# A change to a kernel

A Trainium2 kernel in Tile. Each change is traced through the code before it is run; then its result is given, and at the end why.

## The inputs

From the reference program:

~~~python
D_MODEL = 1024
BATCH = 1
SEQ = 512
DEPTH = 2
CTX_LEN = 256
GRID_W = 64
RWKV_HEADS = 8
RWKV_HEAD_DIM = 64
RWKV_W = RWKV_HEADS * RWKV_HEAD_DIM
DECAY_LORA = 64
ICLR_LORA = 64
GATE_LORA = 128
RWKV_COLS = 3 * RWKV_W + DECAY_LORA + ICLR_LORA + GATE_LORA
N_DIR = 2
DIFF_HEADS = 8
DIFF_HEAD_DIM = 32
DIFF_V_DIM = 2 * DIFF_HEAD_DIM
DIFF_QK = DIFF_HEADS * 2 * DIFF_HEAD_DIM
DIFF_W = DIFF_HEADS * DIFF_V_DIM
DIFF_COLS = 2 * DIFF_QK + DIFF_W
IN_COLS = RWKV_COLS + DIFF_COLS
MIX_W = RWKV_W + DIFF_W
D_FF = 4 * D_MODEL
Q_BLOCK = 128
ROPE_BASE = 10000.0
NORM_EPS = 1e-6
LNX_EPS = 64e-5
SUBLN_EPS = 1e-5
kernel_name = "hybrid_rwkv7_diffattn_dit"
_drawn_inputs = setup_inputs
def setup_inputs(seed: int = 0) -> dict:
    key = jax.random.key(seed)
    ks = jax.random.split(key, 32)
    f32 = jnp.float32
    D = D_MODEL
    nrm = lambda k, shape, s: jax.random.normal(k, shape, f32) * s
    return {
        "x": nrm(ks[0], (BATCH, SEQ, D), 1.0),
        "c": nrm(ks[1], (BATCH, D), 1.0),
        "ctx": nrm(ks[2], (BATCH, CTX_LEN, D), 1.0),
        "c_ctx": nrm(ks[3], (D,), 1.0),
        "ada_w": nrm(ks[4], (DEPTH, D, 6 * D), 0.5 * D ** -0.5),
        "ada_b": nrm(ks[5], (DEPTH, 6 * D), 0.02),
        "g_pre_mix": 1.0 + nrm(ks[6], (DEPTH, D), 0.02),
        "g_post_mix": 1.0 + nrm(ks[7], (DEPTH, D), 0.02),
        "g_pre_mlp": 1.0 + nrm(ks[8], (DEPTH, D), 0.02),
        "g_post_mlp": 1.0 + nrm(ks[9], (DEPTH, D), 0.02),
        "w_in": nrm(ks[10], (DEPTH, D, IN_COLS), D ** -0.5),
        "shift_mu": jax.random.uniform(ks[11], (DEPTH, RWKV_COLS), f32),
        "k_k": 0.85 + nrm(ks[12], (DEPTH, RWKV_W), 0.02),
        "k_a": 1.0 + nrm(ks[13], (DEPTH, RWKV_W), 0.02),
        "w0": jax.random.uniform(ks[14], (DEPTH, N_DIR, RWKV_W), f32, -3.0, 0.0),
        "w_b": nrm(ks[15], (DEPTH, N_DIR, DECAY_LORA, RWKV_W), 0.1),
        "a0": nrm(ks[16], (DEPTH, N_DIR, RWKV_W), 0.1),
        "a_b": nrm(ks[17], (DEPTH, N_DIR, ICLR_LORA, RWKV_W), 0.1),
        "g_b": nrm(ks[18], (DEPTH, GATE_LORA, RWKV_W), GATE_LORA ** -0.5),
        "r_k": nrm(ks[19], (DEPTH, RWKV_HEADS, RWKV_HEAD_DIM), 0.1),
        "lnx_g": 1.0 + nrm(ks[20], (DEPTH, RWKV_W), 0.02),
        "lnx_b": nrm(ks[21], (DEPTH, RWKV_W), 0.02),
        "lam_q1": nrm(ks[22], (DEPTH, DIFF_HEAD_DIM), 0.1),
        "lam_k1": nrm(ks[23], (DEPTH, DIFF_HEAD_DIM), 0.1),
        "lam_q2": nrm(ks[24], (DEPTH, DIFF_HEAD_DIM), 0.1),
        "lam_k2": nrm(ks[25], (DEPTH, DIFF_HEAD_DIM), 0.1),
        "subln_g": 1.0 + nrm(ks[26], (DEPTH, DIFF_V_DIM), 0.02),
        "w_out": nrm(ks[27], (DEPTH, MIX_W, D), MIX_W ** -0.5),
        "w_ff1": nrm(ks[28], (DEPTH, D, D_FF), D ** -0.5),
        "w_ff2": nrm(ks[29], (DEPTH, D_FF, D), D_FF ** -0.5),
    }
def setup_inputs(seed=0):
    import zlib
    import numpy as np
    out = dict(_drawn_inputs(seed))
    spreads = {}
    factors = {'g_pre_mix': 5.218,
     'g_post_mix': 6.535,
     'g_pre_mlp': 6.364,
     'g_post_mlp': 6.776,
     'k_k': 64.0,
     'k_a': 37.324,
     'a0': 5.614,
     'lnx_g': 64.0,
     'lnx_b': 64.0,
     'lam_q1': 8.0,
     'lam_k1': 8.0,
     'lam_q2': 46.644,
     'lam_k2': 23.642,
     'subln_g': 61.444}
    for name, (base, spread) in spreads.items():
        noise = np.random.default_rng([zlib.crc32(name.encode()), seed]).standard_normal(out[name].shape)
        drawn = base * np.exp(spread * noise) if base else spread * noise
        out[name] = jnp.asarray(drawn.astype(out[name].dtype))
    for name, factor in factors.items():
        out[name] = (out[name] * factor).astype(out[name].dtype)
    return out
~~~

## The kernel

This version passes the check below. Parts that the changes do not touch are left out, as marked.

~~~python
import math
from contextlib import ExitStack
from itertools import islice
import numpy as np
import concourse.bass as bass
import concourse.tile as tile
from concourse import mybir
F32 = mybir.dt.float32
F32R = mybir.dt.float32r
AF = mybir.ActivationFunctionType
ALU = mybir.AluOpType
AX = mybir.AxisListType
PSUM = bass.MemoryType.PSUM
DRAM = bass.MemoryType.DRAM
L = 2
D = 1024
T = 768
# ... lines 18 to 24 left out
POFF = {}
# ... lines 26 to 31 left out
DOFF = {}
# ... lines 33 to 44 left out
def shape_consts():
# ... lines 46 to 54 left out
    sr, tr = np.where(low, s, rev(s)), np.where(left, rev(t), t)
# ... lines 56 to 70 left out
def host_layout(inputs):
    g = {k: np.ascontiguousarray(v) for k, v in inputs.items()}
    A = {}
# ... lines 74 to 91 left out
    P = np.zeros((L, 128, NPC), np.float32)
# ... lines 93 to 114 left out
    def add(self, g):
        self.q.append(g)
# ... lines 117 to 135 left out
class K:
    def __init__(self, tc, I, out, dbg=None, stop=None):
        self.tc, self.nc, self.I, self.out = tc, tc.nc, I, out
# ... lines 139 to 141 left out
    def n(self, s):
        self.uid += 1
        return f"{s}_{self.uid}"
    def pool(self, es, name, bufs, space=None, side=None):
# ... lines 146 to 148 left out
        return es.enter_context(self.tc.tile_pool(name=self.n(name), bufs=bufs, reuse_waits="tile", **kw))
    def run(self):
        with ExitStack() as es:
# ... lines 152 to 155 left out
            self.dr = es.enter_context(self.tc.tile_pool(name="dr", bufs=1, space=DRAM))
# ... lines 157 to 161 left out
    def setup(self):
        nc, I = self.nc, self.I
# ... lines 164 to 168 left out
        self.ident, self.bones, self.hsel, self.mf, self.mb = (C(k) for k, _ in CCOLS)
        self.pw1 = self.cp.tile([128, 1], F32, name="pw")
# ... lines 171 to 174 left out
        nc.scalar.activation(th, cc, AF.Tanh, scale=0.5)
        nc.vector.tensor_scalar(th, th, 0.5, 0.5, ALU.mult, ALU.add)
        self.sc = self.cp.tile([128, 8, 32], F32, name="sc")
        nc.gpsimd.memset(self.sc, 0.0)
        nc.vector.tensor_tensor(self.sc[:, :, 0:2], cc, th, ALU.mult)
        self.pc, self.dc, self.nlam, self.mods = [], [], [], {}
        for l in range(L):
# ... lines 182 to 187 left out
            P, Q = (lambda k: p[:, slice(*POFF[k])]), (lambda k: d[:, slice(*DOFF[k])])
# ... lines 189 to 210 left out
    def Q(self, l, k):
        return self.dc[l][:, slice(*DOFF[k])]
# ... lines 213 to 217 left out
    def ada_half(self, l, ch, hf, ps, tag):
        nc = self.nc
        acc = ps.tile([128, 128], F32, name=self.n("adar"), tag=tag, bufs=1 if tag == "a" else 2)
        for kp in range(4):
            raw = self.raw(self.I["ada_w"][l, ch, hf, kp // 2][:, 2 * (kp % 2):2 * (kp % 2) + 2], [128, 2, 512])
            for k in range(2):
                for g in range(4):
                    nc.tensor.matmul(acc[32 * g:32 * g + 32, :], self.sc[:, 2 * kp + k, :],
                                     raw[:, k, g * 128:g * 128 + 128], start=(kp + k == 0), stop=(kp == 3 and k == 1),
                                     skip_group_check=True)
# ... lines 228 to 230 left out
    def ada_cols(self, l, kind, ps, tag="m"):
# ... lines 232 to 237 left out
        for hf in range(2):
            sl = slice(4 * hf, 4 * hf + 4)
            for s in range(2):
# ... lines 241 to 244 left out
                pt = ps.tile([128, 128], F32, name=self.n("adat"), tag=tag, bufs=1 if tag == "a" else 2)
# ... lines 246 to 256 left out
    def ada_rows(self, l, kind, ps, tag="m"):
# ... lines 258 to 271 left out
    def rstd(self, ss, n, eps, cols):
        nc = self.nc
        m = self.sm.tile([128, cols], F32, name=self.n("ms"), tag="ms")
        nc.vector.tensor_scalar(m, ss, 1.0 / n, eps, ALU.mult, ALU.add)
        r = self.sm.tile([128, cols], F32, name=self.n("rs"), tag="rs")
        nc.gpsimd.tensor_tensor(r, m, self.pw1.to_broadcast([128, cols]), ALU.pow)
        return r
# ... lines 279 to 284 left out
    def split_w(self, src, shape, raws=None, pool=None, tiles=None):
# ... lines 286 to 288 left out
        for i, raw in enumerate(raws or self.halves(src, shape)):
# ... lines 290 to 293 left out
    def mm3(self, out, pairs, step=8, start=True):
# ... lines 295 to 297 left out
        for i, (sh, sl, mh, ml) in enumerate(pairs):
            for j, (a, b) in enumerate(((sh, mh), (sh, ml), (sl, mh))):
                nc.tensor.matmul(out, a, b, start=(start and i == 0 and j == 0),
                                 stop=(i == n - 1 and j == 2), skip_group_check=not start)
# ... lines 302 to 304 left out
    def now(self, gen):
        for _ in gen:
            pass
    def new_hT(self):
        t = {}
        for g in (1, 0):
            for f in "hl":
                t[f, g] = self.hpool.tile([128, 4, T], F32R, name=self.n("h" + f), tag=f"h{f}{g}")
        self.hTg = t
        return [[t[f, k // 4][:, k % 4] for k in range(8)] for f in "hl"]
    def norm(self, x, xn, junk):
        nc = self.nc
        junk = junk()
        ss = self.sm.tile([128, 1], F32, name=self.n("ss"), tag="ss")
        nc.scalar.activation(junk, x, AF.Square, accum_out=ss)
        r = self.rstd(ss, 1024.0, 1e-6, 1)
        nc.vector.tensor_scalar(xn, x, r, None, ALU.mult)
    def norm_T(self, xn, group, mods, hT, pool, ps, toks):
# ... lines 323 to 327 left out
        for kt in range(8):
            pt = ps()
            for j in range(2):
                nc.tensor.transpose(pt[:, j], xn[j][:, kt * 128:kt * 128 + 128], self.ident)
            a, b = Am[:, kt, group:group + 1], Bm[:, kt, group:group + 1]
            h = cut(hh[kt])
            f = pool.tile([128, 2, 128], F32, name=self.n("hf"), tag="hf", bufs=3)
            if kt % 2:
                nc.scalar.activation(f, pt, AF.Identity, scale=a, bias=b)
                nc.gpsimd.tensor_copy(h, f)
            else:
                nc.scalar.activation(h, pt, AF.Identity, scale=a, bias=b)
                nc.vector.tensor_scalar(f, pt, a, b, ALU.mult, ALU.add)
            o = (nc.gpsimd if kt % 2 else nc.vector).tensor_tensor(cut(hl[kt]), f, h.bitcast(F32), ALU.subtract)
        self.normed = o.ins
    def layer(self, l):
        nc, I = self.nc, self.I
        last = l == L - 1
        if l == 0:
# ... lines 347 to 351 left out
            with ExitStack() as es:
# ... lines 353 to 357 left out
                xT = np_.tile([128, 8, T], F32, name="xT", bufs=1)
                gen = self.ada_cols(0, "mix", ps)
                next(gen)
                for i in range(6):
                    x = xp.tile([128, 1024], F32, name=self.n("x"), tag="x")
                    nc.scalar.dma_start(x, self.xsrc[i])
                    junk = np_.tile([128, 1024], F32, name=self.n("junk"), tag="junk", bufs=3)
                    ss = self.sm.tile([128, 1], F32, name=self.n("ss"), tag="ss")
                    nc.scalar.activation(junk, x, AF.Square, accum_out=ss)
                    r = self.rstd(ss, 1024.0, 1e-6, 1)
                    nc.vector.tensor_scalar(junk, x, r, None, ALU.mult)
                    for hf in range(2):
                        pt = ps.tile([128, 4, 128], F32, name=self.n("pt"), tag="pt")
                        for k in range(4):
                            kt = hf * 4 + k
                            nc.tensor.transpose(pt[:, k, :], junk[:, kt * 128:kt * 128 + 128], self.ident)
                        dst = xT[:, hf * 4:hf * 4 + 4, i * 128:i * 128 + 128]
                        if hf == 0:
                            nc.scalar.copy(dst, pt)
                        else:
                            nc.vector.tensor_copy(dst, pt)
                Am, Bm = self.mods[(0, "mix")]
                for q in gen:
                    if q is None:
                        continue
                    for kt in range(4 * q, 4 * q + 4):
                        f = np_.tile([128, T], F32, name=self.n("hf"), tag="hf", bufs=2)
                        for g, sl in ((1, slice(0, 256)), (0, slice(256, 768))):
                            a, b = Am[:, kt, g:g + 1], Bm[:, kt, g:g + 1]
                            nc.scalar.activation(hh[kt][:, sl], xT[:, kt, sl], AF.Identity, scale=a, bias=b)
# ... lines 388 to 390 left out
        if "dhT" in self.dbg and l == self.dbg.get("layer", 0):
            with ExitStack() as es:
                dp = self.pool(es, "dbgp", 2)
                for kt in range(8):
                    f = dp.tile([128, T], F32, name=self.n("df"), tag="df")
                    nc.vector.tensor_tensor(f, self.hT[0][kt].bitcast(F32), self.hT[1][kt].bitcast(F32), ALU.add)
                    nc.sync.dma_start(self.dbg["hT"][kt], f)
        if self.phase_wr(l, last):
# ... lines 399 to 403 left out
        self.phase_o(l, last)
        if self.stop == f"{l}o":
            return
        self.phase_f(l, last)
        if last:
            self.hes.close()
    def phase_wr(self, l, last):
        nc, tc, I = self.nc, self.tc, self.I
        hh, hl = self.hT
        dr = self.dr
        self.zd = dr.tile([17, 128, T], F32, name=f"zd{l}")
        zpos = lambda j: ZI(j // 4, j % 4) if j < 8 else j + 4
        self.gd = dr.tile([4, 128, T], F32, name=f"gd{l}")
        self.vnd = dr.tile([T, 512], F32, name=f"vnd{l}")
        self.od = dr.tile([8, 128, T], F32, name=f"od{l}")
        qd = [[dr.tile([128, T], F32, name=f"qd{l}_{j}_{s}") for s in range(2)] for j in range(8)]
        LAT, CTX, ALL = slice(256, 768), slice(0, 256), slice(0, 768)
        i0 = 2 if last else 0
        esl, esr, esp = ExitStack(), ExitStack(), ExitStack()
        wpw = [self.pool(esl, "wp", 1) for _ in range(2)]
# ... lines 424 to 429 left out
        ep = self.pool(esr, "ep", 2, side="right")
        p1 = self.pool(esr, "p1", 2, PSUM, side="right")
        psc = self.pool(esr, "psc", 2, PSUM, side="right")
        vn = vp.tile([128, 6, 512], F32, name=self.n("vn"))
# ... lines 434 to 443 left out
        def flush():
            while pend:
                pend.pop(0)()
# ... lines 447 to 456 left out
        def big(pairs, n):
            step = 6 if n == 512 else 12
            def products(ps):
                yield from ((1.3 for _ in self.mm3(ps, pairs, step)))
# ... lines 461 to 467 left out
        def run_posts(limit):
            k = 0
            while k < len(posts) and limit > 0:
                if posts[k][0] <= clock[0]:
                    yield from posts.pop(k)[1]()
# ... lines 473 to 475 left out
        def qk_post(j, raw, wc):
            def rot(ps):
                nc.tensor.matmul(ps, perm, raw[:, LAT], start=True, stop=True)
            def evac(ps):
# ... lines 480 to 482 left out
                def split():
                    nc.vector.tensor_tensor(raw[:, LAT], raw[:, LAT], t2, ALU.add)
                    rg = ALL if wc else LAT
                    h = zp.tile([128, T], F32, name=self.n("qh"), tag="zs")
                    lo = zp.tile([128, T], F32, name=self.n("ql"), tag="zr")
# ... lines 488 to 494 left out
        def qk_evac(j, sl, wc, box):
            def evac(ps):
                if not box:
                    box.append(zp.tile([128, T], F32, name=self.n("qraw"), tag="qraw"))
                nc.scalar.activation(box[0][:, sl], ps, AF.Copy, scale=32.0 ** -0.5 if j < 4 else 1.0)
# ... lines 500 to 502 left out
        def sums_post(q, sq, sl):
            def mm(ps):
                nc.tensor.matmul(ps, self.hsel[:, q * 8:q * 8 + 8], sq[:, sl], start=True, stop=True)
            def evac(ps):
                if q == 0 and sl is CTX:
                    sums.append(z1p.tile([8, T], F32, name=self.n("ssum"), tag="ssum"))
# ... lines 509 to 516 left out
        def rnorm_post():
            def mm(ps):
                for i in range(6):
                    nc.tensor.transpose(ps[:, i, :], sums[0][:, i * 128:i * 128 + 128], self.ident[0:8, 0:8])
            def evac(ps):
                rn = self.sm.tile([128, 48], F32, name=self.n("rn"), tag="rn", bufs=1)
                nc.vector.tensor_scalar(rn, ps.rearrange("p a b -> p (a b)"), 1e-24, None, ALU.max)
                nc.gpsimd.tensor_tensor(rn, rn, self.pw1.to_broadcast([128, 48]), ALU.pow)
# ... lines 525 to 530 left out
        def kk_post(q, g, r6, box):
            n3 = 4 if g == 0 else 2
            sl = slice(g * 512, g * 512 + n3 * 128)
            def mm(ps):
                if g == 0:
                    ex = zp.tile([128, 6, 2, 64], F32, name=self.n("ex"), tag="zs")
                    nc.vector.tensor_copy(ex, r6[:, :, 2 * q:2 * q + 2].unsqueeze(3).to_broadcast([128, 6, 2, 64]))
                    kr = zp.tile([128, T], F32, name=self.n("kr"), tag="qraw")
                    nc.sync.dma_start(kr, self.zd[ZI(1, q)])
                    box.extend([ex.rearrange("p i h c -> p (i h c)"), kr])
                for i in range(n3):
                    ti = g * 4 + i
                    nc.tensor.transpose(ps[:, i * 128:i * 128 + 128], box[0][:, ti * 128:ti * 128 + 128], self.ident)
# ... lines 544 to 549 left out
        def vt_post(q, g, zr, box):
            n3 = 4 if g == 0 else 2
            def mm(ps):
                if g == 0:
                    box.append(zp.tile([128, T], F32, name=self.n("vs"), tag="qraw"))
                for i in range(n3):
                    ti = g * 4 + i
                    nc.tensor.transpose(ps[:, i * 128:i * 128 + 128], zr[:, ti * 128:ti * 128 + 128], self.ident)
            def evac(ps):
                vs = box[0]
                nc.scalar.copy(vs[:, g * 512:g * 512 + n3 * 128], ps)
# ... lines 561 to 565 left out
        def gate_post(q, sl, zr, box, rg):
            def mm(ps):
                if sl is LAT:
                    box.append(zp.tile([128, T], F32, name=self.n("gs"), tag="qraw"))
                nc.tensor.matmul(ps, gb[:, q * 128:q * 128 + 128], zr[:, sl], start=True, stop=True)
            def evac(ps):
                nc.scalar.copy(box[0][:, sl], ps)
                if sl is CTX or last:
                    nc.sync.dma_start(self.gd[q, :, rg], box[0][:, rg])
            return lambda: unit([128, sl.stop - sl.start], small(mm, 0.9 if sl is LAT else 0.45), evac)
        def rw_evac(j, sl, wc, box):
            z = zpad
            mu1, muh = self.Q(l, "mu1")[:, j:j + 1], self.Q(l, "muh")[:, j:j + 1]
            o = 1 if sl is CTX else 3
            def evac(ps):
                if not box:
                    box.extend([zp.tile([128, T], F32, name=self.n("zr"), tag="zr"),
                                zp.tile([128, T], F32, name=self.n("zs"), tag="zs")])
                zr, s = box
                a, b = sl.start + o, sl.stop + o
                nc.scalar.copy(z[:, a:b], ps)
                nc.scalar.activation(zr[:, sl], ps, AF.Identity, scale=mu1)
# ... lines 588 to 590 left out
            def finish():
# ... lines 592 to 599 left out
                if 4 <= j < 8:
                    sq = zp.tile([128, T], F32, name=self.n("sq"), tag="zs")
                    nc.scalar.activation(sq, zr, AF.Square, scale=self.P(l, "kk")[:, j - 4:j - 3])
                    for x in (CTX, LAT):
                        posts.append((now, sums_post(j - 4, sq, x)))
# ... lines 605 to 608 left out
                if j == 13:
                    nc.scalar.activation(zr[:, rg], zr[:, rg], AF.Tanh, scale=0.5)
                    nc.vector.tensor_scalar(zr[:, rg], zr[:, rg], 0.5, 0.5, ALU.mult, ALU.add)
                    for q in range(4):
                        b2 = []
                        for x in ((LAT,) if last else (LAT, CTX)):
                            posts.append((now, gate_post(q, x, zr, b2, rg)))
            return evac
        def stream(order):
            loads = (r for p in order for r in self.halves(I["w_in"][l, p], [128, 8, 256]))
            ring = [next(loads) for _ in range(3)]
            def feed():
                for _ in range(2):
                    yield ring.pop(0)
                    ring.extend(islice(loads, 1))
            w = self.split_w(None, [128, 8, 256], feed(), wpw[0])
            for n, p in enumerate(order):
                wh, wl = w
                nxt = lambda: self.split_w(None, [128, 8, 256], feed(), wpw[(n + 1) % 2])
                if p >= 11:
# ... lines 629 to 631 left out
                    elif order[n - 1:n + 1] == [11, 12]:
# ... lines 633 to 636 left out
                    for i, b in turns:
# ... lines 638 to 644 left out
                        yield from unit([128, 256], big([(hh[k][:, tk], hl[k][:, tk], wb[0][:, k, :], wb[1][:, k, :])
                                                         for k in range(8)], 256),
                                        lambda ps, i=i, cs=cs: nc.scalar.copy(vn[:, i, cs], ps))
# ... lines 648 to 650 left out
                else:
                    for c in range(2):
                        cs = slice(c * 128, c * 128 + 128)
                        box = []
                        if p >= 7:
                            j = (p - 7) * 2 + c
                            wc = not (last and p < 9)
                            ev = qk_evac
                        else:
                            j = p * 2 + c
                            wc = not (last and (j < 4 or j == 13))
                            ev = rw_evac
                        for sl in (CTX, LAT) if wc else (LAT,):
                            m = sl.stop - sl.start
                            yield from unit([128, m], big([(wh[:, k, cs], wl[:, k, cs], hh[k][:, sl], hl[k][:, sl])
                                                           for k in range(8)], m), ev(j, sl, wc, box))
                            if c == 0 and sl is LAT and n + 1 < len(order):
                                w = self.split_w(None, [128, 8, 256], feed(), wpw[(n + 1) % 2])
                        clock[0] += 1
                        yield from run_posts(3)
                ended.add(p)
            while posts or pend:
                flush()
                clock[0] += 1
                yield from run_posts(100)
        def stacks(h):
            j, o = h // 2, (h % 2) * 64
            qs = st.tile([128, 2, T], F32R, name=self.n("qs"), tag="qs")
            ks = st.tile([128, 2, T], F32R, name=self.n("ks"), tag="ks")
            rg = LAT if last else ALL
            for b in range(4):
                nc.gpsimd.dma_start(qs[32 * b:32 * b + 32, :, rg],
                                    qd[j][b // 2][o:o + 64, rg].rearrange("(h p) t -> p h t", p=32))
                nc.gpsimd.dma_start(ks[32 * b:32 * b + 32, :, :],
                                    qd[4 + j][b % 2][o:o + 64, :].rearrange("(h p) t -> p h t", p=32))
            return qs, ks
        def stA(h, i, qs, ks):
# ... lines 688 to 694 stand in the diff
                    k1 = min(k0 + 512, nk * 128)
                    nc.tensor.matmul(sc[:, k0:k1], qs[:, br, tk], ks[:, br, k0:k1], start=True, stop=True)
                nm = self.sm.tile([128, 1], F32, name=self.n("nm"), tag="nm")
                nc.vector.tensor_reduce(nm, sc, AX.X, ALU.max, negate=True)
                ee = ep.tile([128, nk * 128], F32, name=self.n("e"), tag=f"e{br}")
                nc.scalar.activation(ee, sc, AF.Exp, bias=nm, accum_out=ls[:, br:br + 1])
                e.append(ee)
# ... lines 702 to 713 stand in the diff
                for k in range(k0, k1):
                    nc.tensor.transpose(pt[:, (k - k0) * 128:(k - k0) * 128 + 128],
                                        e[0][:, k * 128:k * 128 + 128], self.ident)
                if k0 == 0:
# ... lines 718 to 757 stand in the diff
        proj.until(lambda: all(("qk", j) in ended for j in (0, 1, 4, 5)))
        side = Fill()
        R = None
        items = [(h, i) for h in range(8) for i in range(i0, 6)]
        per = FILLS[l]
        sk = {0: stacks(0)}
        sa, sb, sn = [], [], Fill()
        for n in range(len(items) + 2):
            f = lambda: (proj(per) if proj.q else side(1))
            if not proj.q and esl is not None:
                esl.close()
                self.hes.close()
                esl = None
                if self.stop != f"{l}w":
                    R = self.recurrence(l, last, esp, side)
            if n < len(items):
                h, i = items[n]
                if i == i0 and h + 1 < 8:
                    if h == 3:
                        proj.until(lambda: 12 in ended)
                        proj.until(lambda: all(("qk", j) in ended for j in (2, 3, 6, 7)))
# ... lines 779 to 799 stand in the diff
            esl.close()
            self.hes.close()
            if self.stop != f"{l}w":
                R = self.recurrence(l, last, esp, side)
        if l == self.dbg.get("layer", 0):
            if "z" in self.dbg:
                for j in range(13):
                    nc.sync.dma_start(self.dbg["z"][j], self.zd[zpos(j)])
                for j in range(4):
                    nc.sync.dma_start(self.dbg["kk"][j], self.zd[ZI(2, j)])
                    nc.sync.dma_start(self.dbg["gate"][j], self.gd[j])
                    nc.sync.dma_start(self.dbg["odT"][j], self.od[4 + j])
                nc.sync.dma_start(self.dbg["vn"], self.vnd)
        esr.close()
        if R is None:
            return True
        R()
        esp.close()
        return False
    def recurrence(self, l, last, es, side):
        nc, tc, I, dr = self.nc, self.tc, self.I, self.dr
        tp = self.pool(es, "tp", 1)
        iv = self.pool(es, "iv", 1)
        pwp = self.pool(es, "prepw", 1)
        setp = [self.pool(es, "sets", 1) for _ in range(4)]
        one = self.pool(es, "one", 1)
        pms = [self.pool(es, "pmr", 1, PSUM) for _ in range(2)]
        def bank(shape):
            p = pms.pop(0)
            pms.append(p)
            return p.tile(shape, F32, name=self.n("pb"), tag="m")
        late = {}
        wab = pwp.tile([128, 2, 512], F32, name=self.n("wab"))
        nc.sync.dma_start(wab, I["wab"][l].rearrange("d p c -> p d c"))
        ltz = [tp.tile([128, 2, 128], F32, name=self.n("ltz")) for _ in range(2)]
# ... lines 835 to 841 left out
        sc = [one.tile([128, 4, 64], F32, name=self.n("sc")) for _ in range(2)]
# ... lines 843 to 847 left out
        def prep_a(n, d, pp):
            need_y = not (last and n < 2)
# ... lines 850 to 855 left out
            ld = tp.tile([128, 6, 128], F32, name=self.n("ld"), tag="ld", bufs=3)
# ... lines 857 to 859 left out
            for p in range(2):
                cs = slice((pp + p) * 128, (pp + p) * 128 + 128)
                nc.tensor.matmul(pw[:, p, :, :], wab[:, d, cs], lt, start=True, stop=True, skip_group_check=True)
            th = tp.tile([128, 2, 128], F32, name=self.n("th"), tag="th", bufs=2)
            ta = tp.tile([128, 2, 128], F32, name=self.n("ta"), tag="ta", bufs=2)
            q = d * 4 + pp
            for p in range(2):
                nc.scalar.activation(th[:, p, :], pw[:, p, 0, :], AF.Tanh, scale=0.5,
                                     bias=self.Q(l, "w0h")[:, q + p:q + p + 1])
            for p in range(2):
                nc.scalar.activation(ta[:, p, :], pw[:, p, 1, :], AF.Tanh, scale=0.5,
                                     bias=self.Q(l, "a0h")[:, q + p:q + p + 1])
            return ld, th, ta
        def prep_b(n, d, pp, ld, th, ta):
            need_y = not (last and n < 2)
            if pp == 0:
# ... lines 876 to 879 left out
                dcv = one.tile([128, 8], F32, name=self.n("dc"), tag=f"dc{d}", bufs=3)
# ... lines 881 to 892 left out
            sg = tp.tile([128, 4, 65], F32, name=self.n("sg"), tag="sg", bufs=2)
            nc.gpsimd.memset(sg[:, :, 0:1] if d == 0 else sg[:, :, 64:65], 0.0)
            nc.gpsimd.tensor_scalar(sg[:, :, off:off + 64], v4(th), 0.5, 0.5, ALU.mult, ALU.add)
            cs = tp.tile([128, 4, 65], F32, name=self.n("cs"), tag="cs", bufs=2)
# ... lines 897 to 901 left out
            ex = tp.tile([128, 4, 65], F32, name=self.n("ex"), tag="ex", bufs=2)
            nc.scalar.activation(ex, cs, AF.Exp, scale=-EM)
            xi = tp.tile([128, 4, 65], F32, name=self.n("xi"), tag="sg", bufs=2)[:, :, 0:64]
            nc.scalar.activation(xi, cs[:, :, off:off + 64], AF.Exp, scale=EM, bias=self.lh)
            yield
            m1 = th
            for p in range(2):
                nc.scalar.activation(m1[:, p, :], ta[:, p, :], AF.Identity, scale=self.P(l, "ka")[:, pp + p:pp + p + 1],
                                     bias=self.Q(l, "kac")[:, pp + p:pp + p + 1])
            nc.vector.tensor_tensor(m1, m1, k, ALU.mult)
            nc.vector.scalar_tensor_tensor(ta, ta, 1.0, kk, ALU.add, ALU.mult)
            BK = tp.tile([128, 4, 128], F32, name=self.n("BK"), tag="BK", bufs=2)
# ... lines 914 to 920 left out
            for hf in range(2):
                hs = slice(hf * 64, hf * 64 + 64)
                pgt = bank([128, 4, 128])
                for u in range(4):
                    nc.tensor.matmul(pgt[:, u, 0:nn], BK[hs, u, :], KR[hs, 2 * pp + u, 0:nn],
                                     start=True, stop=True, skip_group_check=True)
                nc.vector.tensor_tensor(G[:, us, hf, 0:nn], pgt[:, :, 0:nn],
                                        msk[:, 0:nn].unsqueeze(1).to_broadcast([128, 4, nn]), ALU.mult)
            yield
            pt = bank([128, 512])
            for u in range(4):
                nc.tensor.transpose(pt[:, u * 128:u * 128 + 128], BK[:, u, :], self.ident)
            nc.scalar.copy(BN[:, us, :].rearrange("p u t -> p (u t)"), pt)
# ... lines 934 to 936 left out
        def preps():
            todo = [(n, d, pp) for n in range(6) for d in range(2) for pp in (0, 2)]
            nxt = prep_a(*todo[0])
            for i, it in enumerate(todo):
# ... lines 941 to 964 left out
        def eliminate(N, W, n):
            for t in range(1, 31):
# ... lines 967 to 970 left out
                ve.tensor_tensor(prv, W[:, 0:k, t:t + 1].to_broadcast([128, k, w]),
                                        N[:, t:t + 1, t + 1:32].to_broadcast([128, k, w]), ALU.mult)
# ... lines 973 to 977 left out
        def inv(n):
            N = iv.tile([128, 32, 32], F32, name=self.n("N"), tag="N", bufs=2)
            W = iv.tile([128, 16, 32], F32, name=self.n("W"), tag="W", bufs=2)
# ... lines 981 to 993 left out
            nc.scalar.copy(R, W.rearrange("p s t -> p t s"))
# ... lines 995 to 998 left out
            TT = iv.tile([64, 16, 32], F32, name=self.n("TT"), tag="TT")
# ... lines 1000 to 1011 left out
        def merge(n):
            TT = tts.pop(n)
# ... lines 1014 to 1017 left out
            Z = iv.tile([64, 16, 32], F32, name=self.n("Z"), tag="Z")
            for u in range(16):
                nc.tensor.matmul(zps[e, u, :], Gs[0][a, u, 32:64], TT[a, u, :],
                                 start=True, stop=True, skip_group_check=True)
                nc.tensor.matmul(zps[a, u, :], Gs[1][e, u, 0:32], TT[e, u, :],
                                 start=True, stop=True, skip_group_check=True)
            nc.scalar.copy(Z.rearrange("p u (i r) -> p u r i", r=2), zps.rearrange("p u (r i) -> p u r i", r=2))
            nps = get([64, 16, 32])
            for u in range(16):
                nc.tensor.matmul(nps[a, u, :], Z[e, u, :], Gs[0][e, u, 32:64],
                                 start=True, stop=True, skip_group_check=True)
                nc.tensor.matmul(nps[e, u, :], Z[a, u, :], Gs[1][a, u, 0:32],
                                 start=True, stop=True, skip_group_check=True)
            nc.vector.tensor_copy(Gs[0][a, :, 32:64], nps[a])
            nc.scalar.copy(Gs[1][e, :, 0:32], nps[e])
        def step(n, j):
            need_y = not (last and n < 2)
# ... lines 1035 to 1037 left out
            for d in range(2):
                q = j if d == 0 else 1 - j
                t0 = tau(n, d) * 128 + q * 64
                uv = uvp.tile([128, 8, 64], F32, name=self.n("uv"), tag=f"uv{d}", bufs=2)
# ... lines 1042 to 1045 left out
            for d in range(2):
                s = S[d]
                q = s["q"]
                X = s["X"] = px[d].tile([128, 512], F32, name=self.n("X"), tag=f"X{d}")
                for h in range(8):
                    w = mw if h == 0 else 64
                    nc.tensor.matmul(X[0:w, h * 64:h * 64 + 64], s["G"][64:128, h - h % 2 + q, h % 2, 0:w],
                                     s["uv"][64:128, h, :], start=(h == 0), stop=False, skip_group_check=True)
                for p in range(4):
                    nc.tensor.matmul(X[0:mw, p * 128:p * 128 + 128], s["KR"][:, 2 * p + q, 0:mw], sbd[:, d, p, :],
                                     start=False, stop=False, skip_group_check=True)
                xs = s["xs"] = xsd[d]
                nc.scalar.mul(xs[0:64], X[0:64, :], -1.0)
                yield
            for d in range(2):
                s = S[d]
                up = us[:, d]
                for h in range(8):
                    nc.tensor.matmul(up[(h % 2) * 64:(h % 2) * 64 + 64, h // 2, :], s["G"][:, h - h % 2 + s["q"], h % 2, 0:64],
                                     s["xs"][:, h * 64:h * 64 + 64], start=True, stop=True, skip_group_check=True)
                for hf in range(2):
                    nc.scalar.copy(s["uv"][0:64, hf:8:2, :], up[hf * 64:hf * 64 + 64])
                yield
            if not final:
                for d in range(2):
# ... lines 1071 to 1073 left out
                    for h in range(8):
                        hs = slice((h % 2) * 64, (h % 2) * 64 + 64)
                        nc.tensor.matmul(sp[hs, h // 2, :], s["BN"][:, h - h % 2 + q, hs], s["uv"][:, h, :],
                                         start=True, stop=True, skip_group_check=True)
                    tt = uvp.tile([128, 4, 64], F32, name=self.n("st"), tag="st")
                    nc.vector.tensor_tensor(tt, sp, sc[d], ALU.add)
                    dcv = s["dc"][:, q:8:2].unsqueeze(2).to_broadcast([128, 4, 64])
                    nc.vector.tensor_tensor(sc[d], tt, dcv, ALU.mult)
                    for hf in range(2):
                        hs = slice(hf * 64, hf * 64 + 64)
                        nc.scalar.copy(sbd[hs, d, :, hs], sc[d][hs])
                    yield
            if need_y:
                for d in range(2):
                    s = S[d]
                    X = s["X"]
                    for h in range(8):
                        ks = slice(0, 64 if h == 0 else 128)
                        nc.tensor.matmul(X[64:128, h * 64:h * 64 + 64],
                                         s["G"][ks, h - h % 2 + s["q"], h % 2, 64:128],
                                         s["uv"][ks, h, :], start=False, stop=(h == 7), skip_group_check=True)
                    ti, hp = s["t0"] // 128, (s["t0"] // 64) % 2
                    if ti not in ytiles:
                        ytiles[ti] = [fp.tile([128, 512], F32, name=self.n("Y"), tag="Y", bufs=4), {}]
                    Yt, seen = ytiles[ti]
                    yo = Yt[hp * 64:hp * 64 + 64, :]
                    if hp not in seen:
                        seen[hp] = 1
                        nc.scalar.copy(yo, X[64:128, :])
                    else:
                        seen[hp] = 2
                        nc.vector.tensor_tensor(yo, X[64:128, :], yo, ALU.add)
# ... lines 1106 to 1108 left out
        def finish(ti):
# ... lines 1110 to 1113 left out
            if ti < 2:
                rk = fp.tile([128, 2, 4, 128], F32, name=self.n("frk"), tag="frk")
                v = fp.tile([128, 4, 128], F32, name=self.n("fv"), tag="fv")
                sq = fp.tile([128, 512], F32, name=self.n("ysq"), tag="ysq")
            else:
# ... lines 1119 to 1121 left out
                s = spare.pop(0)
                rk = s[:, 0:1024].rearrange("p (q j t) -> p q j t", q=2, j=4)
                v = s[:, 1024:1536].rearrange("p (j t) -> p j t", j=4)
                sq = s[:, 1536:2048]
# ... lines 1126 to 1130 left out
            s8 = self.sm.tile([128, 8], F32, name=self.n("y8"), tag="y8")
            nc.vector.tensor_reduce(s8, y3, AX.X, ALU.add)
            mn = self.sm.tile([128, 8], F32, name=self.n("mn"), tag="mn")
            nc.vector.tensor_scalar(mn, s8, -1.0 / 64, None, ALU.mult)
            nc.vector.tensor_tensor(y3, y3, mn.unsqueeze(2).to_broadcast([128, 8, 64]), ALU.add)
            nc.scalar.activation(sq, Yt, AF.Square)
            v8 = self.sm.tile([128, 8], F32, name=self.n("v8"), tag="v8")
            nc.vector.tensor_reduce(v8, sq.rearrange("p (h c) -> p h c", h=8), AX.X, ALU.add)
            rs = self.rstd(v8, 64.0, 64e-5, 8)
            nc.vector.tensor_tensor(y3, y3, rs.unsqueeze(2).to_broadcast([128, 8, 64]), ALU.mult)
            yield
            nc.gpsimd.tensor_tensor(r, r, k, ALU.mult)
            nc.gpsimd.tensor_tensor(r, r, self.P(l, "rk").rearrange("p (q c) -> p q c", q=2).unsqueeze(3).to_broadcast([128, 2, 2, 128]), ALU.mult)
# ... lines 1144 to 1149 left out
            pt = bank([128, 4, 128])
            for p in range(4):
                nc.tensor.transpose(pt[:, p, :], Yt[:, p * 128:p * 128 + 128], self.ident)
            o1 = sq.rearrange("p (j t) -> p j t", j=4)
            for p in range(4):
                nc.scalar.activation(o1[:, p, :], pt[:, p, :], AF.Identity, scale=self.P(l, "lng")[:, p:p + 1],
# ... lines 1156 to 1158 left out
            nc.sync.dma_start(self.od[0:4, :, tok].rearrange("j p t -> p j t"), o1)
# ... lines 1160 to 1165 left out
        def rest():
            nonlocal uvp, fp, px, us, xsd
            side.drain()
            setp.extend([self.pool(es, "sets", 1) for _ in range(2)])
            uvp = self.pool(es, "uvp", 2)
            xsd = [uvp.tile([128, 512], F32, name=self.n("xs"), bufs=1) for _ in range(2)]
# ... lines 1172 to 1174 left out
            pg, pa, *px = (self.pool(es, "pg", 1, PSUM) for _ in range(4))
# ... lines 1176 to 1186 left out
            for n in range(6):
# ... lines 1188 to 1190 left out
                elif n < 5:
                    self.now(inv(n + 1))
                for j in range(2):
                    nst = 0
                    for _ in step(n, j):
# ... lines 1196 to 1200 left out
                        for _ in range(4):
# ... lines 1202 to 1205 left out
                while done:
                    work.add(finish(done.pop(0)))
# ... lines 1208 to 1230 left out
    def phase_o(self, l, last):
        nc, tc, I, dr = self.nc, self.tc, self.I, self.dr
        pairs = ([] if last else [(0, 1)]) + [(3, 4), (2, 5)]
        tiles = [i for p in pairs for i in p]
# ... lines 1235 to 1237 left out
        with ExitStack() as es:
            olp = self.pool(es, "ol", 3)
            W = [self.w_tiles([128, 8, 256], self.pool(es, "wp", 1)) for _ in range(4)]
# ... lines 1241 to 1245 left out
            pt = lambda: ppt.tile([128, 2, 128], F32, name=self.n("pt"), tag="pt")
# ... lines 1247 to 1274 left out
                        pv = pm[units % 4].tile([128, 256], F32, name=self.n("po"), tag="po")
# ... lines 1276 to 1291 left out
    def phase_f(self, l, last):
        nc, tc, I, dr = self.nc, self.tc, self.I, self.dr
        hh, hl = self.hT
        hT = self.hTg
        i0 = 2 if last else 0
        groups = ([] if last else [(0, 1)]) + [(3, 4), (2, 5)]
        cut = lambda a, i, j: a.rearrange("p (i t) -> p i t", t=128)[:, i:j + 1:j - i]
        nt = (6 - i0) // 2
        W = nt * 128
        H = [slice((i0 + nt * a) * 128, (i0 + nt * a) * 128 + W) for a in range(2)]
        HS = [slice(0, W), slice(W, 2 * W)]
        add, sub = ALU.add, ALU.subtract
        with ExitStack() as es:
            sp = self.pool(es, "fs", 1)
            sq = [sp.tile([128, 2 * W], F32, name=self.n("fs")) for _ in range(4)]
# ... lines 1307 to 1420 left out
            def ff1(b, S):
                S1, S2, S3, S4 = S
                A = {(a, k): tuple(hT[f, k][:, :, H[a]] for f in "hl") for a in range(2) for k in range(2)}
# ... lines 1424 to 1438 left out
                X = times(A[0, 0], weights())
# ... lines 1440 to 1450 left out
                X = times(S3, weights())
# ... lines 1452 to 1469 left out
            A = {(a, k): [sq[2 * k + i][:, HS[a]] for i in range(2)] for a in range(2) for k in range(2)}
            def ff2(b):
# ... lines 1472 to 1492 left out
                C11, Z, Q, V = ([t[:, o:o + 512] for t in ts] for ts in (t0, t1) for o in (0, 512))
# ... lines 1494 to 1496 left out
                X = times(a11, weights())
# ... lines 1498 to 1584 left out
def kernel(**inputs):
    import concourse.bacc as bacc
    from concourse.bass_utils import run_bass_kernel_spmd
    A = host_layout(inputs)
    nc = bacc.Bacc("TRN2", target_bir_lowering=False, num_devices=1)
    I = {k: nc.dram_tensor("in_" + k, v.shape, mybir.dt.from_np(v.dtype), kind="ExternalInput").ap()
         for k, v in A.items()}
# ... lines 1592 to 1596 left out
~~~

## The check

Each version is built for the chip and then run in the instruction-level simulator with its race detector on. The run must end, and the outputs must be finite and agree with the reference within bounds. A version can fail by a data race, a semaphore race, a deadlock, NaN or inf, wrong values, a read of memory that it has not written, or a refusal by the build. The simulator fills memory that was never written with NaN and refuses most reads of bytes that still belong to an earlier tile. Tile gives a tile its slot at its first write; tiles of one tag take their slots in the order in which the code first writes them, while other ready work may be reordered; a deadlock over slots is found when the kernel is built. The race detector takes semaphore waits and drains, with what follows from them, as order. Queue order serves between TensorE's matmuls and transposes, except in the row-tile case below; on another engine it does not order a compute instruction's write after an earlier compute instruction's read, whatever the distance. It also counts as data races, when nothing orders them, two engines on one PSUM bank and 32-partition quadrant, reads included; two matmuls from different row tiles of one tiling mode into one bank and quadrant; and two Pool instructions in which different Q7 cores both read or both write the same 16 partitions, the cores being counted from each operand's start partition. A wait on an engine's compute instruction covers its earlier compute instructions. Most reads of SBUF or PSUM bytes last written under another tensor's name are refused, padding included.

## Change 1, to the kernel above

~~~diff
--- before.py
+++ after.py
@@ -688,7 +688,9 @@
             nk = 2 if i < 2 else 6
             tk = slice(i * 128, i * 128 + 128)
             e = []
-            ls = self.sm.tile([128, 2], F32, name=self.n("ll"), tag="ll")
+            if i == i0:
+                sums_of[h] = self.sm.tile([128, 2, 6 - i0], F32, name=self.n("ll"), tag="ll", bufs=3)
+            ls = sums_of[h][:, :, i - i0]
             for br in range(2):
                 sc = psc.tile([128, nk * 128], F32, name=self.n("sc"), tag="sc")
                 for k0 in range(0, nk * 128, 512):
@@ -702,12 +704,11 @@
             return h, i, nk, e, ls
         def stB(s):
             h, i, nk, e, ls = s
-            ri = self.sm.tile([128, 2], F32, name=self.n("ri"), tag="ri")
-            nc.vector.reciprocal(ri, ls)
             nr = self.sm.tile([128, 1], F32, name=self.n("nr"), tag="nr")
-            nc.vector.scalar_tensor_tensor(nr, ls[:, 0:1], self.nlam[l], ri[:, 1:2], ALU.mult, ALU.mult)
+            nc.vector.reciprocal(nr, ls[:, 1:2])
+            nc.vector.scalar_tensor_tensor(nr, ls[:, 0:1], self.nlam[l], nr, ALU.mult, ALU.mult)
             nc.vector.scalar_tensor_tensor(e[0], e[1], nr, e[0], ALU.mult, ALU.add)
-            pT = ep.tile([128, nk * 128], F32, name=self.n("pT"), tag="pT")
+            pT = ep.tile([128, nk * 128], F32, name=self.n("pT"), tag="pT", bufs=3)
             for k0 in range(0, nk, 4):
                 k1 = min(k0 + 4, nk)
                 pt = p1.tile([128, (k1 - k0) * 128], F32, name=self.n("ptr"), tag="tr")
@@ -718,40 +719,50 @@
                     nc.scalar.copy(pT[:, k0 * 128:k1 * 128], pt)
                 else:
                     nc.vector.tensor_copy(pT[:, k0 * 128:k1 * 128], pt)
-            return h, i, nk, pT, ri
-        ots = {}
-        def stC(s):
-            h, i, nk, pT, ri = s
-            if h // 2 not in ots:
-                ots[h // 2] = ap.tile([128, 6, 128], F32, name=self.n("ot"), tag="ot", bufs=2)
-            o = (h % 2) * 64
-            po = p1.tile([128, 64], F32, name=self.n("po"), tag="tr")
+            return h, i, nk, pT
+        ots, sums_of = {}, {}
+        nq = (6 - i0) // 2
+        def stC(pair):
+            h, i, nk, _ = pair[0]
+            if h not in ots:
+                ots[h] = ap.tile([128, nq, 128], F32, name=self.n("ot"), tag="ot", bufs=2)
+            po = p1.tile([128, 128], F32, name=self.n("po"), tag="tr")
             for k in range(nk):
-                nc.tensor.matmul(po, pT[:, k * 128:k * 128 + 128], vn[:, k, h * 64:h * 64 + 64],
-                                 start=(k == 0), stop=(k == nk - 1))
-            nc.scalar.activation(ots[h // 2][:, i, o:o + 64], po, AF.Identity, scale=ri[:, 0:1])
-        def subln(j):
-            o = ots[j][:, i0:6, :]
-            nt = 6 - i0
-            sq = ap.tile([128, nt, 128], F32, name=self.n("osq"), tag="so")
+                for t, s in enumerate(pair):
+                    nc.tensor.matmul(po[64 * t:64 * t + 64, :], vn[:, k, h * 64:h * 64 + 64],
+                                     s[3][:, k * 128:k * 128 + 128], start=(k == 0), stop=(k == nk - 1),
+                                     skip_group_check=True)
+            nc.scalar.copy(ots[h][:, (i - i0) // 2, :], po)
+        def subln(h):
+            o = ots.pop(h).rearrange("p i t -> p (i t)")
+            ll = sums_of.pop(h)
+            sq = ap.tile([128, nq * 128], F32, name=self.n("osq"), tag="so")
             nc.scalar.activation(sq, o, AF.Square)
-            s8 = self.sm.tile([128, 2 * nt], F32, name=self.n("s8"), tag="s8")
-            nc.vector.tensor_reduce(s8, sq.rearrange("p i (h c) -> p (i h) c", h=2), AX.X, ALU.add)
-            r = self.rstd(s8, 64.0, 1e-5, 2 * nt)
+            el = self.sm.tile([128, 2 * nq], F32, name=self.n("el"), tag="el")
+            nc.vector.scalar_tensor_tensor(el, ll[:, 0, :], 1e-5, ll[:, 0, :], ALU.mult, ALU.mult)
+            yield
+            ps = p1.tile([128, 2 * nq], F32, name=self.n("oss"), tag="tr")
+            for q in range(nq):
+                nc.tensor.matmul(ps[:, 2 * q:2 * q + 2], sq[:, q * 128:q * 128 + 128], self.hsel[:, 0:2],
+                                 start=True, stop=True, skip_group_check=True)
+            nc.vector.scalar_tensor_tensor(el, ps, 1.0 / 64, el, ALU.mult, ALU.add)
+            r = self.sm.tile([128, 2 * nq], F32, name=self.n("orr"), tag="orr")
+            nc.gpsimd.tensor_tensor(r, el, self.pw1.to_broadcast([128, 2 * nq]), ALU.pow)
             yield
             yield
-            o3 = o.rearrange("p i (h c) -> p (i h) c", h=2)
-            nc.vector.tensor_tensor(o3, o3, r.unsqueeze(2).to_broadcast([128, 2 * nt, 64]), ALU.mult)
+            rb = ap.tile([128, 2 * nq, 64], F32, name=self.n("orb"), tag="so")
+            nc.vector.tensor_copy(rb, r.unsqueeze(2).to_broadcast([128, 2 * nq, 64]))
             yield
-            oT = ap.tile([128, nt * 128], F32, name=self.n("oT"), tag="so")
-            for k0 in range(0, nt, 4):
-                k1 = min(k0 + 4, nt)
-                pt = p1.tile([128, (k1 - k0) * 128], F32, name=self.n("otp"), tag="tr")
-                for k in range(k0, k1):
-                    nc.tensor.transpose(pt[:, (k - k0) * 128:(k - k0) * 128 + 128], o[:, k, :], self.ident)
-                nc.scalar.activation(oT[:, k0 * 128:k1 * 128], pt, AF.Identity, scale=self.Q(l, "subs"))
-                yield
-            nc.sync.dma_start(self.od[4 + j, :, i0 * 128:T], oT)
+            pt = p1.tile([128, nq * 128], F32, name=self.n("otp"), tag="tr")
+            for q in range(nq):
+                nc.tensor.transpose(pt[:, q * 128:q * 128 + 128],
+                                    rb[:, 2 * q:2 * q + 2, :].rearrange("p i c -> p (i c)"), self.ident)
+            nc.vector.scalar_tensor_tensor(o, o, self.Q(l, "subs"), pt, ALU.mult, ALU.mult)
+            to = self.od[4 + h // 2, h % 2 * 64:h % 2 * 64 + 64, i0 * 128:T].rearrange(
+                "c (q i t) -> i c q t", i=2, t=128)
+            for t in range(2):
+                nc.sync.dma_start(to[t], o[64 * t:64 * t + 64].rearrange("c (q t) -> c q t", t=128))
+            yield
         proj = Fill()
         proj.add(stream(([7, 9, 11, 8, 10, 12] if l == 0 else [11, 12, 7, 9, 8, 10]) + [2, 3, 6, 0, 1, 4, 5]))
         proj.until(lambda: 11 in ended)
@@ -779,21 +790,24 @@
                     sk[h + 1] = stacks(h + 1)
                 sa.append(stA(h, i, *sk[h]))
                 f()
-            if sb:
-                c = sb.pop(0)
-                stC(c)
+            if len(sb) > 1:
+                stC(sb[:2])
+                if sb[1][1] == 5:
+                    sn.add(subln(sb[1][0]))
+                del sb[:2]
                 f()
                 sn(1)
-                if c[0] % 2 and c[1] == 5:
-                    sn.add(subln(c[0] // 2))
+            elif n > 1:
+                f()
+                sn(1)
             if sa and n > 0 and (n < len(items) and len(sa) > 1 or n >= len(items)):
                 sb.append(stB(sa.pop(0)))
                 f()
         while sb:
-            c = sb.pop(0)
-            stC(c)
-            if c[0] % 2 and c[1] == 5:
-                sn.add(subln(c[0] // 2))
+            stC(sb[:2])
+            if sb[1][1] == 5:
+                sn.add(subln(sb[1][0]))
+            del sb[:2]
         sn.drain()
         if esl is not None:
             proj.drain()
~~~

### Trace

1. The diff, in order.
   - stA: `ls` becomes a slice of `sums_of[h]`, [128, 2, 6-i0], tag "ll", `bufs=3`, one per head.
   - stB: `ri` goes; the reciprocal is taken in `nr`; pT gets `bufs=3`.
   - stC takes a pair: `po` is [128,128] PSUM, tag "tr", with `vn` stationary and two 64-column tiles; the result stays unnormalised in `ots[h]`, tag "ot", `bufs=2`, one per head.
   - subln runs per head: `el`, `ps` ("tr"), `r`, `rb` ("so"), `pt` ("tr"), one product in place, two stores.
   - The loop calls stC once two entries stand in `sb`; `sn(1)` runs once per trip.

2. Does `ls` exist before use? `sums_of` is bound after the `def`s but before the first call. At i = i0 the tile is created; `accum_out=ls[:, br:br+1]` writes column i-i0 of rows 0 and 1 for every i. The 6 (or 4) columns are full before `ll[:, 0, :]` is read in subln, which is added only after the pair ending with i = 5. No unwritten byte.

3. stB: `reciprocal(nr, ls[:, 1:2])`, then `nr` is input and output of one [128,1] instruction. Both are SBUF, one element per partition, and Tile orders the read after the write. The value is l0·nlam/l1, and e[0] + nr·e[1] is l0 times the old normalised difference. This agrees with leaving `ri[:, 0:1]` out later.

4. stC: do the two halves spoil each other's accumulation? `po[0:64]` covers quadrants 0 and 1, `po[64:128]` quadrants 2 and 3. The Trainium skill's PSUM page says that `first_mm` clears the bank's bits only on the quadrants written, so the interleaved groups are independent. Both contract over 128 partitions, so there is a single row tile and no row-tile collision. Output [64,128] = vnᵀ(64 columns)·pT, which is channel by token. Pairs have equal nk: items (0,1) have 2 and the rest 6.

5. subln arithmetic. ps[:, 2q+t] sums sq over the partitions selected by `hsel[:, 0:2]`, giving tokens on partitions and item 2q+t on columns, which matches `ll[:, 0, :]`. el = 1e-5·l0² plus ss/64, the correct epsilon for an unnormalised row. The transposed `rb` puts r of item t on partitions 64t..64t+63, matching `o`. Each Vector instruction has at most one PSUM tensor; the Pool power reads SBUF only. `to[t]` is c, q, t with 64 partitions, like its source. The layouts of `hsel` and "subs" are in lines left out.

6. Trips. At n=1 stB(0); n=2 stB(1); n=3 stC(0,1); n=5 stC(2,3). So stC of items (n-3, n-2) falls on odd n, and the last, (30,31) with 32 items, on n=33 = len+1. No entry remains for the tail.

7. Slots of "ot" in layer 0 (6 items per head). subln(h) is added at n=6h+7 and has 5 yields: after `el`, after `r`, an empty one, after `rb`, and after the stores. With one yield per `sn(1)`, the stores are written at 6h+11. The first pair of h+2 comes at 6h+15. This closes. Six calls per head exceed five steps.

8. The same in the last layer, i0=2: 4 items per head. subln(h) is added at n=4h+5, before the `sn(1)` of that trip. There are 4 calls per head against 5 steps. Is there a growing backlog? The body of Fill is left out; `sn(1)` and the bare spacing yields (`yield` twice in a row before `rb`) read as one step per call, since spacing would otherwise have no purpose. If ending a generator costs nothing:
   - subln(0): steps at n=5..9.
   - subln(1): added 9, steps 10..14.
   - subln(2): added 13, steps 15..19.
   - subln(3): steps 20..24.
   - subln(4): added 21, steps 25..29; its `pt`, product and stores are at n=29.
   If ending a generator costs a call, subln(1) to subln(4) come later still.

9. When is each "ot" slot wanted? The first pair of head h is at n=4h+3, the second at 4h+5. Head 3 needs head 1's slot at n=15, after 14: closes. Head 4 needs head 2's at n=19, with the stores at n=19 after stC. Here the first write comes before the releasing work in the code. Is that already fatal? Other ready work may be reordered: `po` of head 4 holds one "tr" slot, the second remains for the `ptr` tiles and `pt`, so subln(2) can finish. Not fatal by itself. Head 5 wants head 3's slot at 23, stores at 24, and its second pair is at 25: also passable.

10. Head 6. First pair at n=27, second at n=29. Its tile needs head 4's slot, since head 5's is still unread by subln(5). At n=27 `po` takes "tr" slot A; its `nc.scalar.copy(ots[h][...], po)` is the first write of ot[6] and cannot obtain a slot. The `ptr` tiles of stB at n=27 and 28 pass through slot B one after another. At n=29 `stC(sb[:2])` runs before `sn(1)`: the second `po` takes B, and its copy goes to the same ot[6], so it is held too.

11. Then `sn(1)` of n=29 writes subln(4)'s last stage: `pt = p1.tile(..., tag="tr")`. p1 is made with 2 buffers, and both are `po` of head 6. `pt` waits for a copy into ot[6]; ot[6] waits for ot[4]; ot[4] is released only after `scalar_tensor_tensor(o, o, ..., pt, ...)` and the two stores. Can `pt` be moved ahead of the second `po`? Tiles of one tag are first written in code order, so it cannot. The chain is a closed cycle.

12. Could an earlier call have relieved it? `sn.drain()` comes only after the loop, and `f()` serves proj or side. So the backlog stands at n=29.

13. The other rings. "ll" with 3: head 7's first write at n=28, head 4's `el` read written at n=25: closes. pT with 3: item n-1 is written while a pair's matmuls are already issued: closes.

14. Forecast. The arithmetic, PSUM quadrants and operands hold. The slot cycle between "tr" and "ot" at head 6 of the last layer is certain under one step per `sn(1)` and is found at build time. The remaining doubt is Fill's unseen step count.

Verdict before the run: it deadlocks (chance of passing: 17 in 100).

### Result

The version deadlocked.

~~~text
DeadlockException: Deadlock detected!
Tile ld_3534_18581 (needed by I-18582, InstDMACopy from kernel.py::872) is waiting for a slot of tag 'ld' of pool 'tp_3006' (bufs=3); all of that tag's slots are held by ld_3281_17547, ld_3506_18454, ld_3521_18520.
Tile ot_3343_17755 (needed by I-17769, InstTensorCopy from kernel.py::735) is waiting for a slot of tag 'ot' of pool 'ap_2634' (bufs=2); all of that tag's slots are held by ot_3177_17177, ot_3262_17470.
Tile osq_3415_17993 (needed by I-17994, InstActivation from kernel.py::740) is waiting for a slot of tag 'so' of pool 'ap_2634' (bufs=1); all of that tag's slots are held by orb_3372_17848.
Tile otp_3392_17922 (needed by I-17923, InstMatmult from kernel.py::758) is waiting for a slot of tag 'tr' of pool 'p1_2637' (bufs=2); all of that tag's slots are held by po_3344_17756, po_3389_17902.
Tile e_3403_17960 (needed by I-17961, InstActivation from kernel.py::702) is waiting for a slot of tag 'e0' of pool 'ep_2636' (bufs=2); all of that tag's slots are held by e_3360_17815, e_3384_17886.
Tile sc_3428_18031 (needed by I-18032, InstMatmult from kernel.py::698) is waiting for a slot of tag 'sc' of pool 'psc_2638' (bufs=2); all of that tag's slots are held by sc_3401_17955, sc_3425_18024.
Tile TT_3460_18141 (needed by I-18142, InstDMACopy from kernel.py::1015) is waiting for a slot of tag 'TT' of pool 'iv_3007' (bufs=1); all of that tag's slots are held by TT_3388_17895.
If the tiles on a line above must be live at the same time, raise bufs= for their tag or give some of them another tag.
  line 1607, in kernel: with tile.TileContext(nc, schedule_with_timeline_sim=True) as tc:
~~~

## Trying a fix

Steps 8 to 11 found this cycle: `ot_3343` is head 6's tile, `ot_3177` and `ot_3262` are heads 4 and 5, and `otp_3392` waits behind `po_3344` and `po_3389`. This repair fits `subln` into the last layer's four calls per head; one spacing `yield` exceeds them.

~~~diff
--- before.py
+++ after.py
@@ -749,5 +749,4 @@
             r = self.sm.tile([128, 2 * nq], F32, name=self.n("orr"), tag="orr")
             nc.gpsimd.tensor_tensor(r, el, self.pw1.to_broadcast([128, 2 * nq]), ALU.pow)
-            yield
             yield
             rb = ap.tile([128, 2 * nq, 64], F32, name=self.n("orb"), tag="so")
~~~

With four steps, `subln(h)` runs at trips 4h+5 to 4h+8, and head h+2 first wants its "ot" slot at 4h+11, so the backlog is gone. Layer 0 has six calls for four steps. No buffer is added. The `ld` and `TT` waits are likely consequences of the stall, but rest on left-out lines. A wrong value or race hidden by the failed build remains possible. Chance of passing: 77 in 100.

The patched version passed the check.

The run confirms that one step fewer per head ends the backlog; the patched version was not run on a chip. The patch cures the fault and gives up one trip of spacing between the Pool power and `rb`. The forecast's trips 4h+5 to 4h+8 rest on the left-out body of Fill, read as one step per call. A third buffer for "ot", or more steps per `sn` call, would be another place to mend.

## Why change 1 failed

The rule is Tile's slot order, together with the code: tiles of one tag are first written in the order of the code, so a release that itself needs a slot must be written before newer tiles that wait for that very release fill its ring. Before change 1 the last layer was protected because subln ran once per two heads, with 8 calls of `sn(1)` against its 4 yields.

On a chip. The build stops while the instructions are being ordered, so no program exists and nothing reaches a chip.

The trace in hindsight. The outcome was reached by the right cause. Steps 8 to 11 decided it, and recounted they hold. The count rested on Fill, whose body is left out, read as one step per call. The message does not print head 6: if ending a generator cost a call, subln(2) would reach `pt` at n=21 and head 4 would stick. The pass speaks against that reading: with four yields and a paid ending, subln(5) would reach `pt` only at n=33, after head 7's second `po`, and the ring would close again. The patched version, with only one `yield` removed, settles in the simulator the doubt of step 5 about the layout of `hsel` and "subs".

To carry over. When a change splits paced background work into more, smaller jobs, count the steps each job needs against the calls it gets per round in every layer, and follow any backlog to the trip where an older tile's release needs a slot of a ring that newer waiting tiles already fill.
